# A change to a kernel

A Trainium2 kernel in raw Bass. Each change is traced through the code before it is run; then its result is given, and at the end why.

## The inputs

From the reference program:

~~~python
D_MODEL = 1024
BATCH = 1
SEQ = 512
DEPTH = 1
D_CONV = D_MODEL
CONV_A_WIDTH = 3
EXPAND = 2
D_INNER = EXPAND * D_MODEL
HEAD_DIM = 64
N_HEADS = D_INNER // HEAD_DIM
N_GROUPS = 4
D_STATE = 128
SSD_CONV_WIDTH = 4
CHUNK = 128
D_XBC = D_INNER + 2 * N_GROUPS * D_STATE
D_FF = 2816
FFN_CONV_WIDTH = 3
N_IN = 2 * D_MODEL + 3 * D_CONV + D_INNER + D_XBC + N_HEADS
EPS = 1e-5
DT_MIN = 1e-3
DT_MAX = 1e-1
HGRN_KDIM = 128
HGRN_VDIM = 128
HGRN_HEADS = D_MODEL // HGRN_KDIM
HGRN_WIDTH = HGRN_HEADS * HGRN_KDIM
GLA_CHUNK = 64
SG_CHUNK = 128
SG_GROUP_CH = 128
SG_GROUPS = D_MODEL // SG_GROUP_CH
SG_WIDTH = SG_GROUPS * SG_GROUP_CH
IN_SPLITS = (HGRN_WIDTH, HGRN_WIDTH, HGRN_WIDTH, HGRN_WIDTH, HGRN_WIDTH,
             SG_WIDTH, SG_WIDTH, SG_WIDTH, D_MODEL, D_MODEL)
IN_WIDTH = 5 * HGRN_WIDTH + 3 * SG_WIDTH + 2 * D_MODEL
RMS_EPS = 1e-6
LN_EPS = 1e-5
LB_FLOOR = 1e-20
_drawn_inputs = setup_inputs
def setup_inputs(seed=0):
    out = dict(first_inputs(seed))
    for name, value in second_inputs(seed + 1).items():
        if name != "x":
            out[name + "_2"] = value
    return out
def setup_inputs(seed=0):
    import zlib
    import numpy as np
    out = dict(_drawn_inputs(seed))
    spreads = {}
    factors = {'ssd_conv_b': 3.712,
     'd_skip': 7.921,
     'ssd_norm_w': 5.303,
     'norm_ffn_w': 3.828,
     'ffn_conv_b': 5.904,
     'gnorm_w_2': 4.373,
     'ln_w_2': 6.084,
     'ln_b_2': 30.778,
     'b_s_2': 2.825}
    for name, (base, spread) in spreads.items():
        noise = np.random.default_rng([zlib.crc32(name.encode()), seed]).standard_normal(out[name].shape)
        drawn = base * np.exp(spread * noise) if base else spread * noise
        out[name] = __import__('jax').numpy.asarray(drawn.astype(out[name].dtype))
    for name, factor in factors.items():
        out[name] = (out[name] * factor).astype(out[name].dtype)
    return out
~~~

## The kernel

This version passes the check below. Parts that the changes do not touch are left out, as marked.

~~~python
from contextlib import ExitStack
import numpy as np
import concourse.bass as bass
from concourse import mybir
P = 128
T = 512
D = 1024
KT = D // P
D_INNER = 2 * D
HEADS = 32
HEAD_DIM = 64
GROUPS = 4
D_STATE = 128
D_XBC = D_INNER + 2 * GROUPS * D_STATE
# ... lines 15 to 43 left out
PCOL = dict(zip([n for n, _ in PARAMS], np.cumsum([0] + [c for _, c in PARAMS]).tolist()))
# ... lines 45 to 117 left out
MIX_STEPS = (dict(scale=0, bias=2, turn=3, take=4, mix=5, finish=7),
             dict(scale=9, bias=10, turn=14, take=16, mix=16, finish=18))
# ... lines 120 to 131 left out
    return {k: n for n, k in enumerate(out)}
def fourth_uses():
    out = []
    for h in range(KT):
        if h:
            out += [("stat", h - 1)]
        out += [("mix", j) for j in MIXES[h][:1]] + [("state", h, 0)]
        out += [("state", h, 1)] + [("mix", j) for j in MIXES[h][1:]]
    out += [("stat", KT - 1)]
    return {k: n for n, k in enumerate(out)}
TURN, FOURTH = turns(), fourth_uses()
EARLY, MIXED, FFN_ROWS, SECOND_EARLY, SECOND = range(5)
ROOTED = (MIXED, SECOND)
LATE = 2
V_EARLY = 6
def stream():
    keys = first_stream() + PROLOGUE
    for h in range(KT):
        keys += head_blocks(h)
    keys += [("pa", j) for j in range(KT)] + [("out", j) for j in range(KT)]
    return keys
STREAM = stream()
AT = {k: n for n, k in enumerate(STREAM)}
NBLK = len(STREAM)
assert len(AT) == NBLK
def tiles():
    order, out = {}, {}
    for k in STREAM:
        out[k] = order.setdefault(k[:2], len(order))
    return out
TILE = tiles()
def build(nc, x_in, wall, par_in, consts_in, masks_in, ws_in, bs_in, spill, running, decays, out):
    ctx = ExitStack()
    with ctx:
        base = [-(-nc.sbuf_base // 64) * 64]
        def place(name, shape, dtype, at):
            return nc.alloc_sbuf_tensor_at(name, shape, dtype, offset=at)
        def fixed(name, shape, dtype):
            size = int(np.prod(shape[1:])) * (1 if dtype == U8 else 4)
            at = base[0]
            base[0] += -(-size // 64) * 64
            return place(name, shape, dtype, at)
        def sem(name):
            return ctx.enter_context(nc.semaphore(name))
        lbc = fixed("lbc", [P, 6, 2 * KT], F32)
        ring_at = base[0]
        assert ring_at % 512 == 0, ring_at
        raw = fixed("raw", [P, RAW_RING, KT, P], F32)
        w_low = place("w_low", [P, RAW_RING, KT, P], F32R, ring_at)
        w_high = fixed("w_high", [P, HI_RING, KT, P], F32R)
        x_at = base[0]
        X = fixed("X", [P, KT, T], F32)
        act_at = base[0]
        u_high = fixed("u_high", [P, KT, T], F32R)
        u_low = fixed("u_low", [P, KT, T], F32R)
        cst = fixed("cst", [P, 5, P], F32)
        ident, ones, upper = cst[:, 0], cst[:, 1], cst[:, 2]
        masks = fixed("masks", [P, len(LEVELS), T], U8)
        tok_at = base[0]
        tok = fixed("tok", [P, 3, NCH, HEADS], F32)
        decay_b = fixed("decay_b", [P, HEADS, NCH], F32)
        acum_at = base[0]
        ws_t = fixed("ws_t", [P, KT, P], F32)
        sums = fixed("sums", [P, T], F32)
        eps = fixed("eps", [P, 4], F32)
        w_both = fixed("w_both", [P, KT], F32)
        F = base[0] + (ring_at - base[0]) % 2048
        K = 1024
        par = place("par", [P, NPAR], F32, (nc.sbuf_usable_end - NPAR * 4) // 64 * 64)
        def pcol(name, k=0):
            return par[:, PCOL[name] + k:PCOL[name] + k + 1]
        M = place("M", [P, KT, T], F32, F)
        masks_f = place("masks_f", [P, len(LEVELS), T], F32, F)
        a_high = place("a_high", [P, KT, T], F32R, F + 16 * K)
        a_low = place("a_low", [P, KT, T], F32R, F + 32 * K)
        Y = place("Y", [P, 2 * KT, T], F32, F + 16 * K)
        m_high = place("m_high", [P, KT, T], F32R, F + 16 * K)
        m_low = place("m_low", [P, KT, T], F32R, F + 32 * K)
        t0 = F + 48 * K
        stage = place("stage", [P, 2, 3, T], F32, t0)
# ... lines 212 to 217 stand in the diff
        Cc = [place(f"Cc{k}", [P, T], F32, t0 + (2 + 4 * k) * K) for k in range(2)]
        CBm = [place(f"CBm{k}", [P, NCH, P], F32, t0 + (4 + 4 * k) * K) for k in range(2)]
        xdt = place("xdt", [P, NCH, T], F32, t0 + 10 * K)
        xdec = place("xdec", [P, NCH - 1, T], F32, t0 + 18 * K)
        seg = [place(f"seg{k}", [P, T], F32, t0 + at * K) for k, at in enumerate((24, 26, 56, 58))]
        cexp = [place(f"cexp{k}", [P, T], F32, t0 + at * K) for k, at in enumerate((28, 30, 60, 62))]
        zs = place("zs", [P, 4, T], F32, t0 + 32 * K)
        gsum = place("gsum", [P, GROUPS, T], F32, t0 + 40 * K)
        rows_of = [place(f"rows{k}", [P, T], F32, at) for k, at in enumerate((acum_at, acum_at + 2 * K, F + 112 * K, F + 114 * K))]
        Btok = place("Btok", [P, NCH, P], F32, t0 + 48 * K)
        sig_s = [place(f"sig_s{j}", [P, T], F32, at) for j, at in enumerate(
            [t0 + (48 + 2 * j) * K for j in range(4)] + [t0 + 32 * K, t0 + 34 * K, acum_at, acum_at + 2 * K])]
        early_high = place("early_high", [P, KT, T], F32R, t0 + 16 * K)
        early_low = place("early_low", [P, KT, T], F32R, t0 + 32 * K)
        y_low = place("y_low", [P, 2 * KT, T], F32R, act_at)
        f_high = place("f_high", [P, FT, T], F32R, F)
        f_low = place("f_low", [P, FT, T], F32R, F + 44 * K)
        h1_raw = place("h1_raw", [P, T], F32, F + 88 * K)
        h1_conv = place("h1_conv", [P, T], F32, F + 90 * K)
        h3_raw = place("h3_raw", [P, T], F32, F + 92 * K)
        sq = place("sq", [P, 2, T], F32, F + 94 * K)
        sq_b = place("sq_b", [P, 2, T], F32, F + 98 * K)
        rs = place("rs", [P, T], F32, F + 102 * K)
        sums_b = place("sums_b", [P, T], F32, F + 104 * K)
        scaled = place("scaled", [P, 2, T], F32, F + 106 * K)
        rs_square = place("rs_square", [P, T], F32, F + 113 * K)
        sq_first = place("sq_first", [P, KT, T], F32, F)
        rs_b = place("rs_b", [P, T], F32, tok_at)
        n_tmp = place("n_tmp", [P, T], F32, tok_at)
        zone = [F]
        def here(name, shape, dtype=F32):
            at = zone[0]
            zone[0] += -(-int(np.prod(shape[1:])) * 4 // 32) * 32
            return place(name, shape, dtype, at)
        VG = here("VG", [P, KT, T])
        bh_at = zone[0]
        GB = here("GB", [P, KT, T])
        b_high = place("b_high", [P, KT, T], F32R, bh_at)
        SA = place("SA", [P, KT, T], F32, bh_at)
        bl_at = zone[0]
        UG = here("UG", [P, KT, T])
        b_low = place("b_low", [P, KT, T], F32R, bl_at)
        n_high_rows = place("n_high_rows", [P, KT, T], F32R, bh_at)
        n_low_rows = place("n_low_rows", [P, KT, T], F32R, bl_at)
        ya_high = place("ya_high", [P, KT, T], F32R, bl_at)
        Ya = place("Ya", [P, KT, T], F32, x_at)
        ya_low = place("ya_low", [P, KT, T], F32R, x_at)
        ga_at = zone[0]
        AG = here("AG", [P, 2, 2, 2, T])
        X2 = place("X2", [P, KT, T], F32, ga_at)
        R = here("R", [P, 4, T])
        Q = here("Q", [P, 2, T])
        XL = here("XL", [P, 3, 2, T])
        ln_sq = [XL[:, 2, 0], XL[:, 2, 1]]
        v_tok = here("v_tok", [P, NCH, P])
        att = here("att", [P, T])
        edge_k = place("edge_k", [P, T], F32, tok_at)
        edge_q = here("edge_q", [P, 2, NCH - 1, P])
        Sd = here("Sd", [P, 2, NCH - 1, P])
        k_tok = here("k_tok", [P, NCH - 1, P])
        rsum = here("rsum", [P, T // BOTTOM])
        resets = here("resets", [P, T])
        vn = here("vn", [P, T])
        vt = here("vt", [P, NCH, P])
        mixed = here("mixed", [P, T])
        ln_a = here("ln_a", [P, T])
        bs_row = here("bs_row", [P, KT, P])
        tots = here("tots", [P, 2, 2, NCH])
        dtot = here("dtot", [P, 2, NCH])
        ext = [sums[:], here("ext_back", [P, T + 8])]
        end = (nc.sbuf_usable_end - NPAR * 4) // 64 * 64
        assert zone[0] <= end and F + 116 * K <= end, (zone[0], F, end)
        ps = [ctx.enter_context(nc.psum_tensor(f"bank{k}", [P, T], F32)) for k in range(8)]
        side = ps[ACCS:]
        landed = [sem(f"landed{s}") for s in range(RAW_RING)]
        hi_done, lo_done, block_done = sem("hi_done"), sem("lo_done"), sem("block_done")
        acc_free = [sem(f"acc_free{s}") for s in range(ACCS)]
        s_par, s_cst, s_masks, s_out = sem("s_par"), sem("s_cst"), sem("s_masks"), sem("s_out")
        s_x = [sem(f"s_x{k}") for k in range(KT)]
        s_norm = sem("s_norm")
        half_landed, hi_half, lo_half = [sem(f"half_landed{s}") for s in range(2)], sem("hi_half"), sem("lo_half")
        vstep, astep = sem("vstep"), sem("astep")
        s_init, s_fin = sem("s_init"), sem("s_fin")
# ... lines 301 to 391 left out
        def _(pe):
# ... lines 393 to 484 left out
            pe.wait_ge(s_init, 1)
            for _ in range(3):
                pe.matmul(side[1][:], conv_p[:, 0:P], conv_p[:], start=True, stop=True)
# ... lines 488 to 565 left out
            def after(g, i):
# ... lines 567 to 571 left out
                for j in {6: (0, 1), 7: (2, 3)}.get(i, ()):
                    turn_ssd(("x", g, j), Y[:, 4 * g + j], 6 * g + 2 + j)
# ... lines 574 to 655 left out
                wait_for(pe, f4_free, FOURTH[("stat", h)])
                pe.matmul(side[4][:], ones, mixed[:], start=True, stop=True).then_inc(f4_done, 1)
            def step(h, q):
                for n in LEVELS_AT.get(q, ()):
                    level(h, n)
                if q == 1:
                    if h:
                        output_sum(h - 1)
                    wait_taken(pe, ("i", h))
                    turn(("values", h), R[:, 2], range(NCH))
                if q == 5:
                    pe.wait_ge(e_key, 2 * h + 1)
                    turn(("keys", h, 0), edge_k, range(NCH - 1))
                if q == 6 and h == 0:
                    pe.wait_ge(v_added, KT)
                    sum_of(("var",), mixed[:])
                if q == 8:
                    state(h, 0)
                if q == 9:
                    pe.wait_ge(e_key, 2 * h + 2)
                    turn(("keys", h, 1), edge_k, range(1, NCH))
                if q == 14:
                    state(h, 1)
                for m, j in enumerate(MIXES[h]):
                    if q == MIX_STEPS[m]["turn"]:
                        mix_turn(j)
                    if q == MIX_STEPS[m]["mix"]:
                        if j == 0:
                            pe.wait_ge(s_ws, 16)
                        mix(j)
                if q == 17:
                    output(h)
                if q == 19 and h == KT - 1:
                    output_sum(h)
            for h in range(KT):
                blocks = head_blocks(h)
                steps = half_steps(h)
                for c, key in enumerate(blocks):
                    moving = (b_high, b_low) if key[0] == "pb" else U
                    if key == ("pb", 0):
                        pe.wait_ge(mx_split, KT)
                    wblock(key, moving)
                    for q in steps[2 * c] + steps[2 * c + 1]:
                        step(h, q)
            for j in range(KT):
                wblock(("pa", j), (ya_high, ya_low), ready=None if j else (ya_split, 0))
            for j in range(KT - 1):
                wblock(("out", j), U, ready=None if j else (n_split, 0))
            last_block()
            last_stat(1)
        def lbcol(k, d, h):
            return lbc[:, k, d * KT + h:d * KT + h + 1]
        @block.scalar
        def _(act):
            link = Chain(act, astep)
            def high(n):
                if n >= NBLK:
                    return
                act.wait_ge(landed[n % RAW_RING], 16 * (n // RAW_RING) + 16)
                wait_for(act, block_done, n - HI_RING + 1)
                act.activation(w_high[:, n % HI_RING], raw[:, n % RAW_RING], ACT.Copy).then_inc(hi_done, 1)
            def ahead(key):
                high(AT[key] + AHEAD)
            def evac(key, out, func=ACT.Copy, rows=P, **kw):
                wait_block(act, key)
                give(act.activation(out, bank(key)[0:rows], func, **kw), key)
            def power(out, src, stat, scale, bias):
                act.wait_ge(n_stat, stat)
                link(act.activation(out[:], src, ACT.Ln, scale=scale, bias=bias))
                act.activation(out[:], out[:], ACT.Exp, scale=-0.5).then_inc(n_root, 1)
            def cast(n, k, out):
                act.wait_ge(n_scaled, ROOTED.index(n) * KT + k + 1)
                act.activation(out[:, k], scaled[:, k % 2], ACT.Copy).then_inc(n_high, 1)
            def high_row(k, weight, out):
                act.activation(out[:, k], X[:, k], ACT.Identity, scale=weight).then_inc(n_high, 1)
            def square(n, j, x, second=None):
                act.wait_ge(x_added, (n - 1) * KT + j + 1)
                if j > 1:
                    act.wait_ge(n_sum, n * KT + j - 1)
                ins = act.activation(sq[:, j % 2], x, ACT.Square)
# ... lines 736 to 741 stand in the diff
            def first_row(k):
                act.wait_ge(s_x[k], 16)
                high_row(k, pcol("norm_mix_w", k), early_high)
            def high_half(n, half):
                ks = slice(half * KT // 2, (half + 1) * KT // 2)
                act.wait_ge(landed[n] if half else half_landed[n], 16)
                act.activation(w_high[:, n, ks], raw[:, n, ks], ACT.Copy).then_inc(hi_done if half else hi_half, 1)
            high_half(0, 0)
            act.wait_ge(s_norm, 16)
            first_row(0)
            high_half(1, 0)
            for k in range(1, 4):
                first_row(k)
            high_half(0, 1)
            first_row(4)
            high_half(1, 1)
            for k in range(5, KT):
                first_row(k)
            high(2)
            for k in range(KT):
                first_square(k)
            evac(("conv_c", 0), stage[:, 0, 0])
            high(3)
            evac(("conv_v", 0), stage[:, 0, 1])
            high(4)
            act.wait_ge(s_init, 1)
            power(rs, side[0][:], 1, 1.0 / D, eps[:, 0:1])
            for k in range(2):
                cast(MIXED, k, u_high)
            evac(("conv_b", 0), stage[:, 0, 2])
            high(5)
            for k in range(2, 5):
                cast(MIXED, k, u_high)
            evac(("conv_c", 1), stage[:, 1, 0])
            high(6)
            for k in range(5, KT):
                cast(MIXED, k, u_high)
            evac(("conv_v", 1), stage[:, 1, 1])
            high(7)
            evac(("conv_b", 1), stage[:, 1, 2])
            for j in range(LATE, KT):
                for c, name in enumerate(("conv_c", "conv_v", "conv_b")):
                    ahead((name, j))
                    act.wait_ge(a_used, j - 1)
                    evac((name, j), stage[:, j % 2, c])
            ahead(("dt", 0))
            act.wait_ge(s_par, 16)
            wait_block(act, ("dt", 0))
            act.activation(dtw[:, 3], bank(("dt", 0))[0:HEADS], ACT.Identity,
                           bias=par[0:HEADS, PCOL["dt_bias"]:PCOL["dt_bias"] + 1]).then_inc(d_high, 1)
            wait_taken(act, ("dt", 0))
            link(act.activation(dtw[:, 4], dtw[:, 3], ACT.Abs))
            link(act.activation(dtw[:, 4], dtw[:, 4], ACT.Exp, scale=-1.0))
            act.activation(dtw[:, 4], dtw[:, 4], ACT.Ln, bias=1.0).then_inc(d_ln, 1)
            act.activation(dsmall[:, 0, 0:1], par[0:HEADS, PCOL["a_log"]:PCOL["a_log"] + 1], ACT.Exp).then_inc(d_ln, 1)
            act.wait_ge(d_acum, 1)
            act.activation(dtw[:, 2], dtw[:, 2], ACT.Exp).then_inc(d_exp, 1)
            act.activation(dsmall[:, 0, 4:8], dtw[:, 1, P - 1::P], ACT.Exp).then_inc(d_exp, 1)
            for j in range(KT):
                ahead(("gate_a", j))
                evac(("gate_a", j), M[:, j], ACT.Sigmoid)
            def bounds():
                act.wait_ge(lb_v, 1)
                act.activation(lbc[:, 1], lbc[:, 1], ACT.Exp).then_inc(lb_a, 1)
                act.wait_ge(lb_v, 2)
                act.activation(lbc[:, 1], lbc[:, 1], ACT.Ln).then_inc(lb_a, 1)
                act.activation(lbc[:, 2], lbc[:, 2], ACT.Ln).then_inc(lb_a, 1)
            act.preload_act_table_set(LOG_SET)
            for j in range(KT):
                ahead(("a_out", j))
                if j == 2:
                    bounds()
            table = [LOG_SET]
            def roots_table():
                if table[0] != LOG_SET:
                    act.preload_act_table_set(LOG_SET)
                    table[0] = LOG_SET
            def conv_place(g, e):
                return (Bc[:], Cc[g % 2][:])[e] if e < 2 else Y[:, 4 * g + e - 2]
            def conv_key(g, e):
                return (("ssd_b", g), ("ssd_c", g))[e] if e < 2 else ("ssd_x", 4 * g + e - 2)
            def first_tap(g, e):
# ... lines 824 to 829 left out
                act.activation(conv_place(g, e), bank(conv_key(g, e))[:], ACT.Identity,
                               scale=pcol("ssd_conv_w", xt + 3 * (D_XBC // P)),
                               bias=pcol("ssd_conv_b", xt)).then_inc(c_tap, 1)
# ... lines 833 to 844 left out
            def group_square(g, j):
                act.wait_ge(y_gated, 4 * g + j + 1)
                act.activation(zs[:, j] if j else gsum[:, g], Y[:, 4 * g + j], ACT.Square).then_inc(g_sq, 1)
            def group_root(g):
                roots_table()
                wait_third(act, ("stat", g))
                act.activation(gsum[:, g], third_bank(("stat", g))[:], ACT.Ln, scale=1.0 / (D_INNER // GROUPS),
                               bias=eps[:, 0:1]).then_inc(s3_free, 1)
                act.wait_ge(s3_free, THIRD[("stat", g)] + 1)
                act.activation(gsum[:, g], gsum[:, g], ACT.Exp, scale=-0.5).then_inc(g_root, 1)
# ... lines 855 to 902 left out
            def cast_y(k):
# ... lines 904 to 909 left out
                act.activation(y_high[:, k], Y[:, k], ACT.Copy).then_inc(y_cast, 1)
# ... lines 911 to 959 left out
            link(act.activation(rs[:], side[0][:], ACT.Ln, scale=1.0 / D, bias=eps[:, 0:1]))
            act.activation(rs_b[:], rs[:], ACT.Exp, scale=-1.0).then_inc(n_root, 1)
            link(act.activation(rs[:], rs[:], ACT.Exp, scale=-0.5))
            act.wait_ge(n_prod, 1)
            link(act.activation(rs_b[:], rs_b[:], ACT.Ln, scale=1.0 / D, bias=eps[:, 1:2]))
            act.activation(rs_b[:], rs_b[:], ACT.Exp, scale=-0.5).then_inc(n_root, 1)
# ... lines 966 to 972 left out
            def gate_abs(h):
# ... lines 974 to 977 left out
                for d in range(2):
                    link.until(ks[d])
                    ks[d] = link.mark(act.activation(g[:, d], g[:, d], ACT.Exp, scale=-1.0))
                return ks
            def gate_soft(h, ks):
                g = AG[:, h % 2, :, 1]
                for d in range(2):
                    link.until(ks[d])
                    act.activation(g[:, d], g[:, d], ACT.Ln, bias=1.0).then_inc(g_soft, 1)
            back = ext[1][:, 1:T + 1]
            def gate_floor(h):
                g = AG[:, h % 2, :, 1]
                ks = []
                for d, e in enumerate((ext[0], back)):
                    act.wait_ge(g_log, 2 * h + d + 1)
                    ks.append(link.mark(act.activation(e, g[:, d], ACT.Abs, bias=lbcol(4, d, h))))
                for d, e in enumerate((ext[0], back)):
                    link.until(ks[d])
                    ks[d] = link.mark(act.activation(e, e, ACT.Exp, scale=-1.0))
                return ks
            def gate_low(h, ks):
                for d, e in enumerate((ext[0], back)):
                    link.until(ks[d])
                    act.activation(e, e, ACT.Ln, scale=lbcol(5, d, h), bias=lbcol(5, d, h)).then_inc(g_low, 1)
# ... lines 1002 to 1007 left out
            def level_exp(h, n):
# ... lines 1009 to 1013 left out
                act.activation(x[:, 0], x[:, 0], ACT.Exp, scale=1.0 if n == 0 else -1.0)
                act.activation(x[:, 1], x[:, 1], ACT.Exp, scale=-1.0 if n == 0 else 1.0).then_inc(x_exp, 1)
            ks = None
            for c, key in enumerate(PROLOGUE):
                if c >= V_EARLY:
                    ahead(key)
                if c == V_EARLY:
                    for k in range(V_EARLY):
                        wait_taken(act, ("v", k))
                        act.activation(VG[:, k], VG[:, k], ACT.Gelu_apprx_tanh).then_inc(v_gelu, 1)
                elif c > V_EARLY:
                    before = PROLOGUE[c - 1]
                    evac(before, place_of(before), ACT.Gelu_apprx_tanh if before[0] == "v" else ACT.Copy)
                def ln_square(k):
                    act.wait_ge(v_cent, k + 1)
                    wait_for(act, v_added, k - 1)
                    act.activation(ln_sq[k % 2], VG[:, k], ACT.Square).then_inc(v_sq, 1)
                if key == ("b", 0):
                    act.wait_ge(t_done, TURN[("mean",)] + 1)
                    act.activation(ln_a[:], side[2][:], ACT.Copy, scale=1.0 / D).then_inc(t_free, 1)
# ... lines 1034 to 1051 left out
            def rstd_of(h):
                act.wait_ge(f4_done, FOURTH[("stat", h)] + 1)
                act.activation(mixed[:], side[4][:], ACT.Ln, scale=1.0 / (P * P), bias=eps[:, 1:2]).then_inc(f4_free, 1)
                act.wait_ge(f4_free, FOURTH[("stat", h)] + 1)
                act.activation(mixed[:], mixed[:], ACT.Exp, scale=-0.5, bias=eps[:, 3:4]).then_inc(o_rstd, 1)
            def end_of_head(h):
# ... lines 1058 to 1072 left out
                for key in gelu:
                    through(key, ACT.Gelu_apprx_tanh)
# ... lines 1075 to 1085 left out
            def at_step(h, q, state):
# ... lines 1087 to 1097 left out
                if q == 3:
                    for c in range(NCH - 1):
                        cs = slice(c * P, (c + 1) * P)
                        ins = act.activation(edge_k[:, cs], a[:, 0, cs], ACT.Exp, scale=-1.0, bias=tot[:, 0, c:c + 1])
# ... lines 1102 to 1105 left out
                if q == 7 and h == 0:
                    act.wait_ge(t_done, TURN[("var",)] + 1)
                    act.activation(ln_a[:], side[2][:], ACT.Ln, scale=1.0 / D, bias=eps[:, 2:3]).then_inc(t_free, 1)
                    act.wait_ge(t_free, TURN[("var",)] + 1)
                    act.activation(ln_a[:], ln_a[:], ACT.Exp, scale=-0.5).then_inc(v_rstd, 1)
# ... lines 1111 to 1121 left out
                if q == 12:
                    for c in range(NCH - 1):
                        cs = slice(c * P, (c + 1) * P)
                        ins = act.activation(edge_q[:, 1, c], g[:, 1, cs], ACT.Exp, scale=-1.0, bias=tot[:, 1, c:c + 1])
                    ins.then_inc(e_exp, 1)
                for m, j in enumerate(MIXES[h]):
                    if q == MIX_STEPS[m]["bias"]:
                        act.wait_ge(mx_scaled, j + 1)
                        act.activation(vn[:], vn[:], ACT.Identity, bias=pcol("ln_b_2", j)).then_inc(mx_biased, 1)
                    if q == MIX_STEPS[m]["take"]:
                        act.wait_ge(t_done, TURN[("mix", j)] + 1)
                        if j:
                            act.wait_ge(f4_done, FOURTH[("mix", j - 1)] + 1)
                        act.activation(vt[:].rearrange("p c t -> p (c t)"), side[2][:], ACT.Copy).then_inc(t_free, 1)
                if q == 16:
                    end_of_head(h)
                if q == 17:
                    level_exp(h + 1, 0)
                if q == 18:
                    level_exp(h + 1, 1)
                if q == 19:
                    act.wait_ge(o_mm, h + 1)
                    wait_for(act, mx_split, sum(len(m) for m in MIXES[:h + 1]))
                    act.activation(mixed[:], side[3][:], ACT.Square).then_inc(o_sq, 1)
            def late(h, key):
                if key[0] == "ga":
                    return h < KT - 1
                return key == head_blocks(h)[7] and key in sum(VISIT[h], [])
            before = (0, PROLOGUE[-1])
            for h in range(KT):
                first = {s[0]: key for key, s in zip(head_blocks(h), block_steps(h))}
                state = {}
                for q in range(STEPS):
                    if q in first:
                        key = first[q]
                        ahead(key)
                        if before[1][0] != "pb" and not late(*before):
                            evac(before[1], place_of(before[1]))
                        before = (h, key)
                    at_step(h, q, state)
            for j in range(KT):
                ahead(("pa", j))
                if j == 0:
                    evac(("ma", KT - 1), SA[:, KT - 1])
                    rstd_of(KT - 1)
                    for k in range(KT):
                        wait_taken(act, ("ma", k))
                        act.activation(SA[:, k], SA[:, k], ACT.Sigmoid).then_inc(visit, 1)
            act.preload_act_table_set(LOG_SET)
            for j in range(KT):
                ahead(("out", j))
                if j:
                    square(3, j - 1, X2[:, j - 1])
            for half in range(2):
                ts_ = slice(half * T // 2, half * T // 2 + T // 2)
                act.wait_ge(x_added, 3 * KT + half)
                act.wait_ge(n_sum, 3 * KT + KT - 2)
                act.activation(sq[:, (KT - 1) % 2, ts_], X2[:, KT - 1, ts_], ACT.Square).then_inc(n_sq, 1)
                act.wait_ge(n_stat, 5 + half)
                link(act.activation(rs[:, ts_], side[half][:, 0:T // 2], ACT.Ln, scale=1.0 / D, bias=eps[:, 1:2]))
                act.activation(rs[:, ts_], rs[:, ts_], ACT.Exp, scale=-0.5).then_inc(n_root, 1)
        @block.vector
        def _(dve):
            link = Chain(dve, vstep)
            tt, stt, ts, cp = dve.tensor_tensor, dve.scalar_tensor_tensor, dve.tensor_scalar, dve.tensor_copy
            def low(n):
                if n >= NBLK:
                    return
                dve.wait_ge(hi_done, n + 1)
                if n == AT[("dt", 0)]:
                    second = slice(HEADS, 2 * HEADS)
                    tt(w_high[:, n % HI_RING, :, second], raw[:, n % RAW_RING, :, second],
                       w_high[:, n % HI_RING, :, second].bitcast(F32), ALU.subtract).then_inc(lo_done, 1)
                    return
                tt(w_low[:, n % RAW_RING], raw[:, n % RAW_RING], w_high[:, n % HI_RING].bitcast(F32),
                   ALU.subtract).then_inc(lo_done, 1)
            def ahead(key):
                low(AT[key] + AHEAD)
            def split(value, high, lowp, done):
                link(cp(high, value))
                tt(lowp, value, high.bitcast(F32), ALU.subtract).then_inc(done, 1)
            def causal(out, x, taps, bias=None):
                if bias is None:
                    link(ts(out, x, taps[-1], None, ALU.mult))
                else:
                    link(ts(out, x, taps[-1], bias, ALU.mult, ALU.add))
                for s in range(1, len(taps)):
                    ins = stt(out[:, s:], x[:, :T - s], taps[-1 - s], out[:, s:], ALU.mult, ALU.add)
# ... lines 1210 to 1220 stand in the diff
            def low_row(n, k, weight, high, lowp):
                dve.wait_ge(n_high, n * KT + k + 1)
                stt(lowp[:, k], X[:, k], weight, high[:, k].bitcast(F32), ALU.mult, ALU.subtract).then_inc(s_split, 1)
            def rooted(n, k, weight, r, high, lowp):
                wait_for(dve, s_split, n * KT + k - 1)
                stt(scaled[:, k % 2], X[:, k], weight, r[:], ALU.mult, ALU.mult).then_inc(n_scaled, 1)
            def add_squares(n, k, both=False):
                dve.wait_ge(n_sq, n * KT + k + 1)
                for total, s in ((sums, sq), (sums_b, sq_b))[:2 if both else 1]:
                    ins = tt(total[:], s[:, 0] if k == 1 else total[:], s[:, k % 2], ALU.add)
                    if not both or total is sums_b:
                        ins.then_inc(n_sum, 2 if k == 1 else 1)
                        dve.wait_ge(n_sum, n * KT + k + 1)
            first = (early_high, early_low)
            def low_half(n, half):
                ks = slice(half * KT // 2, (half + 1) * KT // 2)
                dve.wait_ge(hi_done if half else hi_half, n + 1)
                tt(w_low[:, n, ks], raw[:, n, ks], w_high[:, n, ks].bitcast(F32),
                   ALU.subtract).then_inc(lo_done if half else lo_half, 1)
            low_half(0, 0)
            dve.wait_ge(s_norm, 16)
            for k in range(KT):
                low_row(EARLY, k, pcol("norm_mix_w", k), *first)
                if k == 0:
                    low_half(1, 0)
                if k == 3:
                    low_half(0, 1)
                if k == 4:
                    low_half(1, 1)
            low(2)
            for k in range(1, KT):
                dve.wait_ge(n_sq, k + 1)
                ins = tt(sums[:], sq_first[:, 0] if k == 1 else sums[:], sq_first[:, k], ALU.add)
                ins.then_inc(n_sum, 2 if k == 1 else 1)
                dve.wait_ge(n_sum, k + 1)
            low(3)
            U = (u_high, u_low)
            def mixed_row(k):
                rooted(MIXED, k, pcol("norm_mix_w", k), rs, *U)
                if k:
                    finish(MIXED, k - 1, *U)
                if k == KT - 1:
                    finish(MIXED, k, *U)
            def under_root(key, out):
                wait_block(dve, key)
                give(tt(out, bank(key)[:], rs[:], ALU.mult), key)
                wait_taken(dve, key)
            low(4)
            dve.wait_ge(n_root, 1)
            link(tt(rs_square[:], rs[:], rs[:], ALU.mult))
            for k in range(KT):
                mixed_row(k)
                if k in (3, 6):
                    low(5 + (3, 6).index(k))
            dve.wait_ge(s_par, 16)
            link(tt(w_both[:], par[:, PCOL["final_norm_w"]:PCOL["final_norm_w"] + KT],
                    par[:, PCOL["norm_w_2"]:PCOL["norm_w_2"] + KT], ALU.mult))
            for j in range(KT):
                st = stage[:, j % 2]
                if j == 0:
                    low(7)
                if j > LATE:
                    ahead(("conv_c", j))
                    ahead(("conv_v", j))
                wait_taken(dve, ("conv_v", j))
                link(tt(conv_p[:], st[:, 0], st[:, 1], ALU.mult))
                if j < LATE:
                    link(tt(conv_p[:], conv_p[:], rs_square[:], ALU.mult))
                link(causal(conv_o[:], conv_p[:], [pcol("conv_a_w", k * KT + j) for k in range(3)]))
                if j < LATE:
                    low(8 + j)
                    link(tt(conv_o[:], conv_o[:], rs[:], ALU.mult))
                else:
                    ahead(("conv_b", j))
                wait_taken(dve, ("conv_b", j))
                if j == LATE:
                    dve.wait_ge(s_masks, 16)
                    link(cp(masks[:], masks_f[:]))
                tt(conv_o[:], conv_o[:], st[:, 2], ALU.mult).then_inc(a_used, 1)
                dve.wait_ge(a_used, j + 1)
# ... lines 1301 to 1304 left out
            give(tt(dtw[:, 3], dtw[:, 3], bank(("dt", 0))[HEADS:2 * HEADS], ALU.add), ("dt", 0))
            dve.wait_ge(d_ln, 2)
            dt, acum, dec = dtw[:, 0], dtw[:, 1], dtw[:, 2]
            link(stt(dt, dtw[:, 3], 0.0, dtw[:, 4], ALU.max, ALU.add))
# ... lines 1309 to 1311 left out
            link(dve.tensor_tensor_scan(acum, dtw[:, 6], dtw[:, 5], 0.0, ALU.mult, ALU.add))
# ... lines 1313 to 1321 left out
            def bounds():
                lbr = par[:, PCOL["lower_bounds_2"]:PCOL["lower_bounds_2"] + 2 * KT]
                tt(lbc[:, 1], lbr, lbr, ALU.subtract).then_inc(lb_v, 1)
                dve.wait_ge(lb_a, 1)
                link(dve.reciprocal(lbc[:, 2], lbc[:, 1]))
                link(tt(lbc[:, 1], lbc[:, 1], lbc[:, 2], ALU.mult))
                link(tt(lbc[:, 0], lbc[:, 1], lbc[:, 1], ALU.subtract))
                link(ts(lbc[:, 5], lbc[:, 0], -1.0, 1.0, ALU.mult, ALU.add))
                link(cp(lbc[:, 1], lbc[:, 5]))
                ts(lbc[:, 2], lbc[:, 0], LB_FLOOR, 2.0 ** 40, ALU.max, ALU.mult).then_inc(lb_v, 1)
                dve.wait_ge(lb_a, 3)
                link(ts(lbc[:, 2], lbc[:, 2], -40.0 * float(np.log(2.0)), None, ALU.add))
                link(tt(lbc[:, 3], lbc[:, 2], lbc[:, 1], ALU.subtract))
                link(tt(lbc[:, 4], lbc[:, 1], lbc[:, 2], ALU.subtract))
# ... lines 1336 to 1346 left out
            def conv(g, e):
                key = (("ssd_b", g), ("ssd_c", g))[e] if e < 2 else ("ssd_x", 4 * g + e - 2)
                xt = g + (2 * KT if e == 0 else 2 * KT + GROUPS) if e < 2 else 4 * g + (e - 2)
                out = (Bc[:], Cc[g % 2][:])[e] if e < 2 else Y[:, 4 * g + e - 2]
                dve.wait_ge(c_tap, 6 * g + e + 1)
                for s in range(1, 4):
                    ins = stt(out[:, s:], bank(key)[:, :T - s], pcol("ssd_conv_w", xt + (3 - s) * (D_XBC // P)),
                              out[:, s:], ALU.mult, ALU.add)
# ... lines 1355 to 1368 left out
            def states(g):
# ... lines 1370 to 1373 left out
                for k in range(1, NCH - 1):
# ... lines 1375 to 1378 left out
                    tt(xdec[:, k], xdec[:, k], side[2 * k][:], ALU.add).then_inc(st_taken, 1)
# ... lines 1380 to 1394 left out
            def take_y(g, j):
                dve.wait_ge(s_y, 8 * g + 2 * j + 2)
                y = Y[:, 4 * g + j]
                stt(y, y, pcol("d_skip", 4 * g + j), side[2 if j % 2 == 0 else 4][:], ALU.mult, ALU.add).then_inc(s_ytaken, 1)
# ... lines 1399 to 1401 left out
            def add_square(g, j):
# ... lines 1403 to 1405 left out
                tt(gsum[:, g], gsum[:, g], zs[:, j], ALU.add).then_inc(g_sum, 1)
            def norm_row(k):
                dve.wait_ge(g_root, k // 4 + 1)
                dve.wait_ge(y_gated, k + 1)
                stt(Y[:, k], Y[:, k], pcol("ssd_norm_w", k), gsum[:, k // 4], ALU.mult, ALU.mult).then_inc(y_normed, 1)
# ... lines 1411 to 1446 left out
            def split_y(k):
                dve.wait_ge(y_cast, k + 1)
                tt(y_low[:, k], Y[:, k], y_high[:, k].bitcast(F32), ALU.subtract).then_inc(y_split, 1)
# ... lines 1450 to 1454 left out
            for m, key in enumerate(S_OUT):
# ... lines 1456 to 1470 left out
                for j in (0, 1) if key[1] == 1 else (key[1],):
# ... lines 1472 to 1475 left out
                    link(tt(M[:, j], M[:, j], sums[:], ALU.add))
                    split(M[:, j], m_high[:, j], m_low[:, j], m_split)
                    dve.wait_ge(m_split, j + 1)
            def residual(n, j, key, x, both=False, rows=None, weight=None):
# ... lines 1480 to 1484 left out
                give(tt(x[:, j], x[:, j], bank(key)[:], ALU.add), key)
# ... lines 1486 to 1549 left out
            def gate_sums(h, d):
# ... lines 1551 to 1553 left out
                link(stt(e, g[:, d], lbcol(3, d, h), e, ALU.max, ALU.add))
                if d == 0:
                    link(dve.tensor_tensor_scan(g[:, 0], resets[:], e, 0.0, ALU.mult, ALU.add))
                    cp(tot[:, 0], g[:, 0, P - 1::P])
                    link(stt(a[:, 0], g[:, 0], lbcol(1, 0, h), a[:, 0], ALU.subtract, ALU.subtract))
                else:
                    link(dve.tensor_tensor_scan(g[:, 1], ext[1][:, 0:T], resets[:], 0.0, ALU.add, ALU.mult))
                    tt(tot[:, 1], g[:, 1, P - 1::P], e[:, P - 1::P], ALU.add)
                    link(stt(a[:, 1], a[:, 1], lbcol(1, 1, h), g[:, 1], ALU.add, ALU.add))
            def two(x, at, step, w):
                return bass.AP(x.tensor, x.offset + at, [x.ap[0], [step, 2], [2 * w, T // (2 * w)], [1, w]])
            def diff(h, n):
# ... lines 1566 to 1580 left out
                else:
                    a, g = (AG[:, h % 2, 0 if n else 1, k].rearrange("p (b t) -> p b t", t=BOTTOM) for k in range(2))
                    link(tt(rsum[:], g[:, :, 1], g[:, :, 2], ALU.add))
                    mid = rsum[:].rearrange("p (b o) -> p b o", o=1).to_broadcast([P, T // BOTTOM, BOTTOM])
                    stt(x[:, 0].rearrange("p (b t) -> p b t", t=BOTTOM), mid, -0.5, a, ALU.mult, ALU.add)
                    stt(x[:, 1].rearrange("p (b t) -> p b t", t=BOTTOM), mid, -0.5, g, ALU.mult, ALU.add).then_inc(x_diff, 1)
# ... lines 1587 to 1595 left out
            def put(h, n):
# ... lines 1597 to 1606 left out
                else:
# ... lines 1608 to 1610 left out
                    tt(att[:], att[:], ahead_of, ALU.add).then_inc(x_put, 1)
            link(dve.memset(ext[1][:, 0:1], 0.0))
            for c, key in enumerate(PROLOGUE):
# ... lines 1614 to 1616 left out
                for k in ks:
# ... lines 1618 to 1621 left out
                    if k:
                        ins = tt(mixed[:], VG[:, 0] if k == 1 else mixed[:], VG[:, k], ALU.add)
# ... lines 1624 to 1626 left out
                def add_square(k):
                    dve.wait_ge(v_sq, k + 1)
                    if k == 1:
                        tt(mixed[:], ln_sq[0], ln_sq[1], ALU.add).then_inc(v_added, 2)
                    elif k:
                        dve.wait_ge(v_added, k)
                        tt(mixed[:], mixed[:], ln_sq[k % 2], ALU.add).then_inc(v_added, 1)
# ... lines 1634 to 1668 left out
            def states(h, d):
# ... lines 1670 to 1672 left out
                for k, n in enumerate(order):
# ... lines 1674 to 1676 left out
                    else:
                        c = n if d == 0 else n + 1
                        ins = stt(Sd[:, d, n], Sd[:, d, order[k - 1]], dtot[:, d, c:c + 1], st, ALU.mult, ALU.add)
# ... lines 1680 to 1682 left out
            def at_step(h, q):
# ... lines 1684 to 1713 left out
                for m, j in enumerate(MIXES[h]):
                    if q == MIX_STEPS[m]["scale"]:
# ... lines 1716 to 1722 left out
                    if q == MIX_STEPS[m]["finish"]:
# ... lines 1724 to 1726 left out
                        tt(mixed[:].rearrange("p (c t) -> p c t", c=NCH), side[4][:].rearrange("p (c t) -> p c t", c=NCH),
                           bs_row[:, j:j + 1].to_broadcast([P, NCH, P]), ALU.add).then_inc(f4_free, 1)
# ... lines 1729 to 1752 left out
            for j in range(KT):
# ... lines 1754 to 1760 left out
                link(tt(n_tmp[:], n_tmp[:], VG[:, j], ALU.add))
# ... lines 1762 to 1770 left out
            def last_row(half, acc):
                ts_ = slice(half * T // 2, half * T // 2 + T // 2)
                dve.wait_ge(half_done, half + 1)
                tt(X2[:, KT - 1, ts_], X2[:, KT - 1, ts_], acc[:, 0:T // 2], ALU.add).then_inc(x_added, 1)
# ... lines 1775 to 1889 left out
~~~

## The check

Each version is built for the chip and then run in the instruction-level simulator with its race detector on. The run must end, and the outputs must be finite and agree with the reference within bounds. A version can fail by a data race, a semaphore race, a deadlock, NaN or inf, wrong values, a read of memory that it has not written, or a refusal by the build. The simulator fills memory that was never written with NaN and refuses most reads of bytes that still belong to an earlier tile.

## Change 1, to the kernel above

~~~diff
--- before.py
+++ after.py
@@ -212,6 +212,7 @@
         conv_p = place("conv_p", [P, T], F32, t0 + 12 * K)
         conv_o = place("conv_o", [P, T], F32, t0 + 14 * K)
         dtw = place("dtw", [HEADS, 8, T], F32, t0 + 22 * K)
+        dtw_t = place("dtw_t", [P, 8, T], F32, t0 + 22 * K)
         dsmall = place("dsmall", [HEADS, 2, NCH * HEADS], F32, t0 + 38 * K)
         y_high = place("y_high", [P, 2 * KT, T], F32R, t0)
         Bc = place("Bc", [P, T], F32, t0)
@@ -736,6 +737,9 @@
                 if second is not None:
                     ins = act.activation(sq_b[:, j % 2], x, ACT.Square, scale=second)
                 ins.then_inc(n_sq, 1)
+            act.wait_ge(s_init, 1)
+            link(act.activation(Y[:, 0:4, 0:P], Y[:, 4:8, 0:P], ACT.Gelu_apprx_tanh, scale=conv_p[:, 0:1], accum_out=dtw_t[:, 0, 0:1]))
+            link(act.activation(Y[:, 0:8, 0:P], Y[:, 8:16, 0:P], ACT.Square, bias=conv_p[:, 0:1], accum_out=dtw_t[:, 0, 1:2]))
             act.preload_act_table_set(LOG_SET)
             def first_square(k):
                 act.activation(sq_first[:, k], X[:, k], ACT.Square).then_inc(n_sq, 1)
@@ -1210,11 +1214,13 @@
                     if s < len(taps) - 1:
                         link(ins)
                 return ins
+            link(dve.memset(Y[:, 4:16], 0.5))
             link(dve.memset(eps[:, 0:1], EPS))
             link(dve.memset(eps[:, 1:2], RMS_EPS))
             link(dve.memset(eps[:, 3:4], -0.5 * float(np.log(P))))
             link(dve.memset(eps[:, 2:3], LN_EPS))
             dve.memset(conv_p[:], 1.0).then_inc(s_init, 1)
+            link(dve.tensor_reduce(out=dtw_t[:, 1, 1:2], in_=Y[:, 4:12, 0:P], axis=mybir.AxisListType.XY, op=ALU.add))
             def finish(n, k, high, lowp):
                 dve.wait_ge(n_high, n * KT + k + 1)
                 tt(lowp[:, k], scaled[:, k % 2], high[:, k].bitcast(F32), ALU.subtract).then_inc(s_split, 1)
~~~

### Trace

1. The diff, hunk by hunk.
   - Hunk 1: adds the name `dtw_t`, [P, 8, T] F32 at `t0 + 22 * K`, the same offset as `dtw` but on 128 partitions.
   - Hunk 2 (scalar): before `preload_act_table_set`, adds a wait on `s_init` and two linked activations. The first reads `Y[:, 4:8, 0:P]` and writes `Y[:, 0:4, 0:P]`. The second reads `Y[:, 8:16, 0:P]` and writes `Y[:, 0:8, 0:P]`. Both read `conv_p[:, 0:1]` and accumulate into `dtw_t[:, 0, 0:1]` and `dtw_t[:, 0, 1:2]`.
   - Hunk 3 (vector): adds a linked memset of `Y[:, 4:16]` first, and a linked `tensor_reduce` of `Y[:, 4:12, 0:P]` into `dtw_t[:, 1, 1:2]` after the `s_init` memset.

2. Addresses, with one row = 512 * 4 = 2 KiB and `t0 = F + 48K`. `Y` covers F+16K to F+48K; row r is at F+16K+2r K. `conv_p` is F+60K to F+62K. `dtw_t` is F+70K to F+86K, inside the space already asserted (F+116K). `early_high` is F+64K to F+80K, so its row 3 starts at F+70K and row 4 at F+72K. The accumulators are therefore elements 0 and 1 of `early_high` row 3, and the reduce result is element 1 of row 4.

3. Are the new operands written before use? The vector engine links the memset of `Y[:, 4:16]` (6144 elements), then the `eps` memsets, then runs `dve.memset(conv_p[:], 1.0).then_inc(s_init, 1)`. The scalar wait for `s_init` >= 1 thus follows rows 4 to 15 and `conv_p`. Activation 1 reads rows 4 to 7, activation 2 rows 8 to 15, all 0.5. No unwritten byte is read.

4. Is each form legal? Input and output counts match: 4 * 128 = 512 and 8 * 128 = 1024. Scale and bias are [P, 1] fp32 operands in SBUF, which the Trainium skill's page "ScalarE: Activation LUTs" allows, along with an accumulator output. The reduce runs over two free dimensions in fp32. Nothing printed suggests a refusal.

5. Can the new wait hang? The vector queue reaches `s_init` through memsets linked only to `vstep`; it waits on nothing from scalar. `s_init` still goes 0 to 1, and the tensor engine's wait and the later scalar wait still pass. This closes.

6. Can scalar's accumulator writes spoil `early_high` row 3? `first_row(3)` is later on the same queue, and `link` waits for both activations. Row 3 is wholly rewritten by `act.activation(out[:, k], X[:, k], ...)` before `low_row` reads it. The scalar side closes.

7. Is activation 2 ordered against the vector reduce? Scalar is released by `s_init`, incremented by the memset in front of the reduce. After it, scalar runs activation 1 (writes rows 0 to 3), then activation 2, which writes rows 0 to 7, columns 0 to 127. Vector meanwhile runs `tensor_reduce(... in_=Y[:, 4:12, 0:P] ...)`. Rows 4 to 7, F+24K to F+32K, columns 0 to 127, are read by vector and written by scalar. The reduce's `link` signals `vstep`, on which vector itself waits; scalar's chain is on `astep`. Scalar has no wait on `vstep` here, and vector waits on no scalar increment before the reduce. Neither direction is ordered: an unordered read against a write. The Trainium skill's overview says engines are independent and joined only through semaphores.

8. Does a slow scalar side close it? Activation 1 and a possible table load probably give the reduce (1024 elements at 1x, somewhat over 1 µs) much of its time. That is timing, not an edge; a detector that works on semaphore order still sees the pair.

9. The reduce output: vector writes `dtw_t[:, 1, 1:2]`, F+72K+4. Scalar's `first_row(4)` writes `early_high[:, 4]` over the same word. Before it, scalar waits on `s_init`, `landed`, `half_landed`, `s_norm` and `s_x`; `high_half` takes no vector semaphore. None of those comes after the reduce, so this is a second unordered pair, write against write. By time the reduce is almost surely first, since vector's `low_row(EARLY, 0)` comes later than its link, so the value would likely survive.

10. Other readers: rows of `Y` share bytes with `a_high` and `a_low`, filled much later, after many cross-engine waits. The three warm-up matmuls only read `conv_p`, as the activations do. Those close.

11. Weighing: values, space and progress look intact. Two pairs lack any order on every schedule; the one met first is activation 2's write of `Y` rows 4 to 7 against the reduce's read. The forecast is a data race reported early in the run.

Verdict before the run: it fails with a data race (chance of passing: 6 in 100).

### Result

The version failed with a data race.

~~~text
RaceCondition: Single-core race (core 0)
WRITE(Y_69) without proper synchronization with prior op READ(Y_69) which is DVE instruction #7, but this WRITE is only synchronized with DVE instructions through #6.
Prior Instruction I-12271 : DVE TensorReduce out=[dt.float32@dtw_t_76_set+513:[[4096, 128], [1, 1]]] in=[dt.float32@Y_69_set+2048:[[8192, 128], [512, 8], [1, 128]]] op=AluOpType.add axis=AxisListType.XY  update:S[vstep]++1
Current Instruction I-9712 : ACT Activation wait:S[astep]>=1 out=[dt.float32@Y_69_set:[[8192, 128], [512, 8], [1, 128]], dt.float32@dtw_t_76_set+1:[[4096, 128], [1, 1]]] in=[dt.float32@Y_69_set+4096:[[8192, 128], [512, 8], [1, 128]], dt.float32@conv_p_73_set:[[512, 128], [1, 1]], 1, 0] func=ActivationFunctionType.Square  update:S[astep]++1
~~~

## Trying a fix

Step 7 found this fault. DVE #7 is the `tensor_reduce`; #6 is the `conv_p` memset that raises `s_init`, the last vector work ordered before the Square's write of `Y`. The reduce must precede that increment, which also orders step 9's `dtw_t` write.

~~~diff
--- before.py
+++ after.py
@@ -1220,6 +1220,6 @@
             link(dve.memset(eps[:, 3:4], -0.5 * float(np.log(P))))
             link(dve.memset(eps[:, 2:3], LN_EPS))
+            link(dve.tensor_reduce(out=dtw_t[:, 1, 1:2], in_=Y[:, 4:12, 0:P], axis=mybir.AxisListType.XY, op=ALU.add))
             dve.memset(conv_p[:], 1.0).then_inc(s_init, 1)
-            link(dve.tensor_reduce(out=dtw_t[:, 1, 1:2], in_=Y[:, 4:12, 0:P], axis=mybir.AxisListType.XY, op=ALU.add))
             def finish(n, k, high, lowp):
                 dve.wait_ge(n_high, n * KT + k + 1)
~~~

The linked reduce completes before the memset that raises `s_init`, so scalar's write of `Y` rows 4 to 7 and `first_row(4)` both follow it. No semaphore count or address changes, and the vector side still waits only on its own chain, so no deadlock arises. What remains is a hidden overlap with a left-out line, or a surprise in the accumulator outputs; both look unlikely, because `early_high` rows 3 and 4 are rewritten before use. Chance of passing: 91 in 100.

The patched version passed the check.

The passing run confirms the cure: both added activations and the reduce stay, and the pair is now ordered. It gives up the reduce's overlap with the first activation and the warm-up matmuls, which share no written bytes with it. "must precede that increment" is too strong: a wait on a later increment or disjoint bytes would also serve. That `link` waits rests on left-out lines. The patched version was not run on a chip.

## Why change 1 failed

The deciding rule is that engines are ordered only by semaphores, and an increment covers no instruction behind it in its own queue. The first half is in the overview of the Trainium skill. Before the change no vector instruction on `Y` stood beside scalar's start, so `s_init` had only the `eps` and `conv_p` memsets to cover.

On a chip the reduce could sum altered values. Its result has no printed reader under `dtw_t`, and the word is later rewritten as `early_high` row 4, so this pair alone would spoil only a dead sum. Damage to an output would need the trace's second pair.

The trace in hindsight. The forecast was right, and step 7 decided it. The message bears out step 8: the detector goes by semaphore order, so likely timing does not hide the pair.

Step 9's second pair, the reduce's word at F+72K+4 against `first_row(4)`, stays likely: the message does not name it, and the loads behind `landed` and `s_x` are in left-out lines. The patched version orders that pair too, because scalar's wait on `s_init` now follows the reduce; no run tested the pair alone. The reason that step 9 gives for the likely outcome does not hold: `low_row(EARLY, 0)` follows the reduce on the vector queue, but scalar does not wait for it before `first_row(4)`, so it says nothing of which write lands first. Step 10 also rested on left-out lines for the later users of those bytes.

To carry over. When an instruction is added anywhere after the one that increments a semaphore, compare its bytes, by rows and columns, with those that the waiting engine touches after that release. The increment does not cover the added instruction, so where the two share a byte in SBUF and at least one writes it, another wait on either side must order them, or the instruction must move ahead of the increment, if that sits on a compute instruction, or use other bytes.
